# A change to a kernel

A Trainium2 kernel in Tile. Each change is traced through the code before it is run; then its result is given, and at the end why.

## The inputs

From the reference program:

~~~python
D_MODEL = 1024
BATCH = 1
SEQ = 256
DEPTH = 2
DEC_BATCH = 1
DEC_SEQ = 1024
PAST_LEN = 256
GRID_W = 64
N_EVEN = (DEPTH + 1) // 2
N_ODD = DEPTH // 2
EPS = 1e-6
CONV_K = 5
NH_A = 4
DK_A = 128
DV_A = 128
CHUNK_A = 64
A_QK = NH_A * DK_A
A_V = NH_A * DV_A
NH_B = 8
HP_B = 64
DSTATE = 128
NG_B = 2
R_B = NH_B // NG_B
CHUNK_B = 64
B_INNER = NH_B * HP_B
B_BC = NG_B * DSTATE
B_XBC = B_INNER + 2 * B_BC
EVEN_SIZES = (2 * A_QK, A_V, A_V, 2 * NH_A, 2 * NH_A, B_INNER, B_XBC, 2 * NH_B)
EVEN_IN = 2 * A_QK + 2 * A_V + 4 * NH_A + B_INNER + B_XBC + 2 * NH_B
EVEN_OUT = A_V + B_INNER
NH_C = 8
NKV_C = 2
G_C = NH_C // NKV_C
HD_C = 64
WINDOW = 128
QBLK = 128
NH_D = 8
Q_RANK = 256
KV_RANK = 128
NOPE_D = 64
ROPE_D = 32
V_D = 64
MLA_SCALE = (NOPE_D + ROPE_D) ** -0.5
ODD_SIZES = (NH_C * HD_C, NKV_C * HD_C, NKV_C * HD_C, Q_RANK, KV_RANK, ROPE_D)
ODD_IN = NH_C * HD_C + 2 * NKV_C * HD_C + Q_RANK + KV_RANK + ROPE_D
ODD_OUT = NH_C * HD_C + NH_D * V_D
D_FF = 4 * D_MODEL
~~~

The reference program's inputs, by name, type and shape:

~~~text
x_prompt: float32 [1, 256, 1024]
x_sample: float32 [1, 1024, 1024]
c: float32 [1, 1024]
state_mlstm_C: float32 [1, 1, 2, 4, 128, 128]
state_mlstm_n: float32 [1, 1, 2, 4, 128]
state_mlstm_m: float32 [1, 1, 2, 4]
state_ssd: float32 [1, 1, 2, 8, 64, 128]
cache_gqa_k: float32 [1, 1, 256, 2, 64]
cache_gqa_v: float32 [1, 1, 256, 2, 64]
cache_mla_ckv: float32 [1, 1, 256, 128]
cache_mla_kpe: float32 [1, 1, 256, 32]
c_ctx: float32 [1024]
w_ada: float32 [2, 1024, 6144]
b_ada: float32 [2, 6144]
norm_g: float32 [2, 4, 1024]
w_up: float32 [2, 1024, 4096]
w_down: float32 [2, 4096, 1024]
w_in_even: float32 [1, 1024, 3616]
conv_a_w: float32 [1, 5, 1024]
conv_a_b: float32 [1, 1024]
conv_b_w: float32 [1, 5, 1024]
conv_b_b: float32 [1, 1024]
gate_b: float32 [1, 16]
a_norm_w: float32 [1, 512]
dt_bias: float32 [1, 2, 8]
a_log: float32 [1, 2, 8]
d_skip: float32 [1, 8]
b_norm_w: float32 [1, 512]
w_out_even: float32 [1, 1024, 1024]
w_in_odd: float32 [1, 1024, 1184]
sink: float32 [1, 8]
q_a_norm: float32 [1, 256]
kv_a_norm: float32 [1, 128]
w_q_b: float32 [1, 256, 768]
w_kv_b: float32 [1, 128, 1024]
w_out_odd: float32 [1, 1024, 1024]
~~~

## The kernel

This version passes the check below. Parts that the changes do not touch are left out, as marked.

~~~python
from contextlib import ExitStack, contextmanager
from itertools import chain, count, cycle, islice
import numpy as np
import concourse.bass as bass
import concourse.tile as tile
from concourse import mybir
F32 = mybir.dt.float32
F32R = mybir.dt.float32r
BF16 = mybir.dt.bfloat16
I32 = mybir.dt.int32
AF = mybir.ActivationFunctionType
ALU = mybir.AluOpType
AX = mybir.AxisListType
P = 128
D = 1024
KD = 8
NT = 10
# ... lines 18 to 48 left out
FILLS = ((),(),((0,2),),(),((0,3),(0,4)))
# ... lines 50 to 64 left out
PRE = 2
# ... lines 66 to 82 left out
def host_constants():
# ... lines 84 to 92 left out
    c["rep"] = np.repeat(np.eye(8, dtype=np.float32), NT, axis=1)
# ... lines 94 to 103 left out
class Net:
    def __init__(self, ctx, tc, a, o, k, dump=None):
# ... lines 106 to 108 left out
        self.act, self.open, self.slots = None, [], []
        self.dram = ctx.enter_context(tc.tile_pool(name="dram", bufs=1, space=DRAM))
        nc = self.nc
        c = self.const
        self.ident = c.tile([P, P], F32, name="ident")
        nc.sync.dma_start(self.ident, k["ident"])
        self.selc = c.tile([P, 2], F32, name="selc")
        nc.sync.dma_start(self.selc, k["selc"])
        self.mhalf = c.tile([P, NT], F32, name="mhalf")
        nc.vector.memset(self.mhalf, -0.5)
        self.fold = c.tile([P, 32], F32, name="fold")
        nc.vector.tensor_reduce(self.fold, self.ident.rearrange("p (r c) -> p c r", r=4), AX.X, ALU.add)
        self.A = {}
        self.B = {}
        for l in range(2):
            for i in range(2):
                self.A[l, i] = c.tile([P, KD, 2], F32, name=f"A{l}{i}")
                self.B[l, i] = c.tile([P, KD, 2], F32, name=f"B{l}{i}")
        self.grow = {(l, i): self.dram.tile([2, D], F32, name=f"grow{l}{i}") for l in range(2) for i in range(2)}
        self.xres = [self.dram.tile([T, D], F32, name=f"xres{i}") for i in range(3)]
    def pool(self, name, bufs=1, psum=False, side=None):
# ... lines 130 to 143 left out
    def leave(self, n):
        for _ in range(n):
# ... lines 146 to 149 left out
    def slot(self, i, q, dtype=F32R):
        return self.slots[i].tile([P, D], dtype, tag=f"w{q}{i}", name=f"w{q}{i}", bufs=1)
    def pair(self, i):
        return [self.slot(i, q) for q in "hl"]
    def x_in(self, stage, t):
        if stage == 0:
# ... lines 156 to 158 left out
        return self.xres[stage - 1][t * P:(t + 1) * P, :]
    def x_out(self, stage, t):
        if stage == 3:
# ... lines 162 to 164 left out
        return self.xres[stage][t * P:(t + 1) * P, :]
# ... lines 166 to 170 left out
            rh, rl = R(k)
            mm(ps, lh, rh, start=first and j == 0, stop=False)
            mm(ps, lh, rl, start=False, stop=False)
            mm(ps, ll, rh, start=False, stop=last and j == n - 1)
    def split(self, raw, hi, lo):
        self.nc.scalar.copy(hi, raw)
        self.nc.vector.tensor_tensor(lo, raw, hi.bitcast(F32), ALU.subtract)
    def rsqrt(self, pool, ss, n, scale, eps=EPS):
        nc = self.nc
        v, r = (pool.tile([P, n], F32, tag="rs%d_%s" % (n if n > 2 else 2, q), name="rs_" + q, bufs=4 if n < NT else None) for q in "vr")
        nc.gpsimd.tensor_scalar(v, ss, scale, eps, ALU.mult, ALU.add)
        nc.gpsimd.tensor_tensor(r, v, self.mhalf[:, 0:n], ALU.pow)
        return r
    def setup_ada(self):
        nc, c = self.nc, self.const
        with self.pool("adas") as sp, self.pool("adaps", psum=True) as pp:
            self.cs = c.tile([P, KD, 32], F32, name="cs")
            nc.vector.memset(self.cs, 0.0)
            cc = sp.tile([P, KD, 2], F32, name="cc")
# ... lines 190 to 196 left out
            ng = sp.tile([20, D], F32, name="ng")
# ... lines 198 to 205 left out
    def ada(self, *args):
        for _ in self.ada_steps(*args):
            pass
    def ada_steps(self, l, j, raw, pp, ptag="mm", pbufs=None, acc=None, turn=None, ahead=1):
# ... lines 210 to 215 left out
        def load(k, o, f):
# ... lines 217 to 219 left out
            (nc.sync, nc.gpsimd, nc.scalar)[AQ if acc else 0].dma_start(w3, self.a["w_ada"][l, k * P:(k + m) * P, j * D + o:j * D + o + f].rearrange("(k p) f -> p k f", p=P))
# ... lines 221 to 247 left out
        if acc:
            y = acc()
            f = y.shape[1] // 2
            todo, got = [(n, k) for n in range(D // f) for k in range(KD)], []
# ... lines 252 to 258 left out
            for n in range(D // f):
# ... lines 260 to 293 left out
    def hT(self, g):
        n = GROUPS[g][1]
        return [(self.act.tile([P, n], F32R, tag=f"hh{g}", name=f"hh{g}_{k}"),
                 self.act.tile([P, n], F32R, tag=f"hl{g}", name=f"hl{g}_{k}")) for k in range(KD)]
    def prenorm(self, x, sp, out=None):
        nc = self.nc
        ss = sp.tile([P, 1], F32, tag="ss", name="ss")
        junk = sp.tile([P, D], BF16, tag="junk", name="junk", bufs=1)
        nc.scalar.activation(junk, x, AF.Square, accum_out=ss)
        r = self.rsqrt(sp, ss, 1, 1.0 / D)
        nc.vector.tensor_scalar(out if out is not None else x, x, r, None, ALU.mult)
    def modulate(self, g, y, nxt, out, tmp, pp, tag="tp", bufs=None, share=()):
        nc = self.nc
        l, i = nxt
        o, n, s = GROUPS[g]
        out[g] = self.hT(g)
        for k in range(KD):
            ps = pp.tile([P, 512], F32, tag=tag, name="tp", bufs=bufs)
# ... lines 312 to 321 left out
    def first(self, raw, pp):
        nc = self.nc
        h, x = [None] * 3, {}
        with self.pool("m0", X0) as mp:
# ... lines 326 to 328 left out
            for g, (o, n, s) in enumerate(GROUPS):
                for t in range(o // P, (o + n) // P):
                    x[t] = mp.tile([P, D], F32, tag="x", name="x0")
                    nc.sync.dma_start(x[t], self.x_in(0, t))
                    self.prenorm(x[t], mp)
                for _ in self.modulate(g, x, (0, 0), h, tmp, pp, "n", 2, SHARE):
                    pass
        return h
    def load_G(self, l, i, tiles):
        for s in range(2):
            self.nc.sync.dma_start(tiles[s], self.grow[l, i][s:s + 1, :].to_broadcast([P, D]))
# ... lines 340 to 348 left out
    def mlp(self, l, h, stage, late, fills, odd=None):
        nc, pp, V, Gp = self.nc, self.pp, self.nc.vector, self.nc.gpsimd
# ... lines 351 to 356 left out
        tp = lambda name: pp.tile([P, 512], F32, tag="tp", name=name)
        dn = lambda name: pp.tile([P, D], F32, tag="dn", name=name)
# ... lines 359 to 374 left out
        def make(k):
# ... lines 376 to 403 left out
            if n == 7:
                R1[v] = self.slot(*HOME[v], F32)
                load_dn(R1[v], v, 1, 0)
        def begin():
            for v in range(4):
                R1[v] = self.slot(*HOME[v], F32)
                load_dn(R1[v], v, 0, 0)
            b = self.slot(5, "h", F32)[:, :512].rearrange("p (v u f) -> p v u f", v=2, u=2)
            for k in range(2):
                load_hid(k, self.slot(4, "hl"[k], F32).rearrange("p (u f) -> p u f", u=2), b[:, k])
            for k in range(2):
                make(k)
        with self.pool("mu", 1) as up:
# ... lines 417 to 445 left out
            def plain(g, w, X):
                n = GROUPS[g][1]
                for c in range(2):
                    ps = mm("ups") if g < 2 else tp("ups")
# ... lines 450 to 457 left out
            def sums(k):
                (b11, b21), (b12, b22) = [[[f32(z) for z in h[g][j]] for j in (k, k + 4)] for g in range(2)]
                t, r1, r2 = [tmp() for _ in range(3)]
# ... lines 461 to 476 left out
            drain(late(tmp))
            t4 += [z for q in "hl" for z in halves(self.slot(5, q, F32))]
            w1 = [self.load(self.up_rows(l, 1, kk), self.pair(2 + kk), self.slot(6, "hl"[kk], F32)) for kk in range(2)]
# ... lines 480 to 484 left out
            def load_up(p):
                raws[p] = []
                for kk in range(2):
                    z = self.slot(6 - p % 2, "hl"[kk], F32).rearrange("p (k f) -> p k f", k=4)
                    nc.sync.dma_start(z, self.up_rows(l, p, kk))
                    raws[p].append(z)
            def units():
                ring = cycle([(i, q) for i in range(3) for q in "hl"][:5])
                load_up(NS)
                for p in range(NS, NP):
                    a11, a21 = [raws[p][0][:, :, c * P:(c + 1) * P] for c in range(2)]
                    a12, a22 = [raws[p][1][:, :, c * P:(c + 1) * P] for c in range(2)]
                    s = [self.slot(3, q, F32).rearrange("p (i k f) -> p i k f", i=2, k=4) for q in "hl"]
                    s1, s2, s3, s4 = [s[i // 2][:, i % 2] for i in range(4)]
                    adds = {0: (s1, a21, a22, add), 1: (s2, s1, a11, sub), 2: (s4, a12, s2, sub), 3: (s3, a11, a21, sub)}
                    for j, u in enumerate((a11, a12, a21, a22, s4, s2, s3, s1)):
# ... lines 501 to 504 left out
                        i, q = next(ring)
                        z = self.slot(i, q).rearrange("p (q k f) -> p q k f", q=2, k=4)
# ... lines 507 to 509 left out
            def unit(i):
                while len(ready) < min(i + 5, 8 * (NP - NS)):
                    ready.append(next(it))
# ... lines 513 to 524 left out
                T4.append([self.act.tile([P, 512], F32R, tag=f"h{q}1", name=f"t4{q}") for q in "hl"])
                self.split(t4[k], *T4[k])
            araw = cycle("hl")
            steps = (_ for f in fills[0] for _ in self.ada_steps(*f, lambda: self.slot(4, next(araw), F32), pp, "tp", None, lambda: self.slot(2, "l", F32), lambda: sx()[:, :512], 1))
            T1, T2, T3 = [[T[i, k] for k in range(4)] for i in (1, 2, 3)]
            for p in range(NS, NP):
# ... lines 531 to 536 stand in the diff
                nc.scalar.copy(s1, a)
                self.gemm4(d[:, :256], u, h[2][:4], True, False)
                u = unit(i + 1)
                self.gemm4(d[:, :256], u, h[2][4:], False, True)
                tiles(X, (0, 0), (1, 0))
                for g in range(2):
# ... lines 543 to 548 left out
                d = tp("d1")
# ... lines 550 to 555 left out
                next(steps, None)
# ... lines 557 to 559 left out
                if p == NP - 1:
                    for _ in steps:
# ... lines 562 to 567 left out
                next(steps, None)
                next(steps, None)
# ... lines 570 to 581 left out
        H = (9, 4, 5, 6, 7), (8, 0, 1, 2, 3)
        cols = (4, 0, 1, 2, 3)
        nxt = None if last else (l + 1, 0)
        def go(it, n=1):
            for _ in range(n):
                next(it, None)
        self.open[self.ps_at].__exit__(None, None, None)
        with self.pool("my") as yp, self.pool("md") as dp, self.tc.manual_schedule(engines=IN_ORDER):
            y = {t: yp.tile([P, D], F32, tag=f"y{t}", name=f"y{t}") for t in H[0] + H[1]}
            C = {(r, n): [y[t][:, n * 512:(n + 1) * 512] for t in H[r]] for r in range(2) for n in range(2)}
            for v in range(4):
                R2[v] = self.slot((0, 2)[v // 2], "hl"[v % 2], F32)
            for v in range(4, 8):
                R2[v] = [self.act.tile([P, 512], F32, tag="hl0", name="r2") for _ in range(2)]
            for v in range(4, 8):
                R1[v] = self.slot(*HOME[v], F32)
                load_dn(R1[v], v, 0, 0)
            NK = 8 * len(names)
# ... lines 600 to 603 left out
            def traw():
                if flow:
                    k = flow.pop(0)
                    raws_t[k] = self.slot(1, "hl"[len(flow) % 2], F32)
# ... lines 608 to 612 left out
            with ExitStack() as es:
                pd = es.enter_context(self.pool("pd", 8, psum=True))
                bank = {}
                def mul(k, whole=None):
# ... lines 617 to 626 left out
                    if whole is not None:
# ... lines 628 to 659 left out
                        for i in range(5):
                            take(m, i)
                with self.pool("mu2") as u2:
                    U = [u2.tile([P, 512], F32, name=f"u2{i}") for i in range(5)]
                    steps = (_ for f in fills[1] for _ in self.ada_steps(*f, lambda: self.act.tile([P, 256], F32, tag="hl2", name="ada_w"), pd, "b", 8, lambda: dp.tile([P, 512], F32, tag="ada_y", name="ada_y", bufs=1), lambda: self.act.tile([P, 256], F32, tag="hl2", name="ada_z"), 3))
                    for k in range(32):
                        pair(k)
                        go(steps, pace(k))
                with self.pool("ms", 2) as sp:
                    tmp = lambda: sp.tile([P, 512], F32, tag="tmp", name="tmp", bufs=2)
                    st = lambda: sp.tile([P, 512], F32, tag="st", name="kvw_raw", bufs=2)
                    junk = lambda: sp.tile([P, D], BF16, tag="sj", name="junk", bufs=1)
                    xr = lambda: dp.tile([P, D], F32, tag="sa", name="xr", bufs=3)
# ... lines 673 to 679 stand in the diff
                            x = (2, "h"), (2, "l"), (3, "h"), (3, "l"), (0, "h")
                            f[5 + n] = self.close_last(t, y[t], G, lambda n=n: self.slot(*x[n], F32), stage, sp, junk, tmp)
                    def closes(w, lo, hi):
                        for n in (w, w - 1, w - 2):
                            if lo <= n < hi:
                                go(f[n], 2)
                    M0 = self.modulate(0, z, nxt, out, tmp, pd, "b", 8) if nxt else iter(())
                    wt = iter(())
                    if odd:
                        odd.h = out
                        wt = odd.kv_weights(self.order, lambda i: [self.slot(4, "hl"[i], F32)] if i < 2 else [st(), st()] if i < 3 else [xr()])
                    ends = [NK - 2, NK - 1] if last else [NK - 1]
                    for k in range(32, ends[0]):
                        pair(k)
                        go(steps, pace(k))
                        if k == 44:
                            go(steps, 99)
                        if k == 41:
                            G.extend(self.slot(6, q, F32) for q in "hl")
                            self.load_G(l, 1, G)
                        closes(k - 43, 0, 5)
# ... lines 701 to 708 left out
                    for i in range(5):
                        for k in ends:
                            mul(k, i)
                        take(LASTP, i)
                        if last:
                            go(f[5 + i])
# ... lines 715 to 721 stand in the diff
                    es.close()
                    self.open[self.ps_at] = self.pool("ps", 2, psum=True)
# ... lines 724 to 742 stand in the diff
    def out_w(self, w, k, pair, raw):
        self.nc.sync.dma_start(raw, w[k * P:(k + 1) * P, :])
        self.split(raw, *pair)
        self.Wo[k] = pair
    def out_x(self, src, k, raw):
# ... lines 748 to 759 left out
    def outproj(self, src, w, l, stage, ks, nx, fills=()):
# ... lines 761 to 766 left out
        pp = self.pp = self.enter(self.pool("ps", 2, psum=True))
        with self.pool("ow", 1) as wp, self.pool("oy", 6) as yp, self.pool("os") as sp:
            self.open_w(7 - len(self.slots))
            ring = lambda n, name: wp.tile([P, T], F32, tag="x", name=name, bufs=3)[:, :n]
            last = lambda q, dtype: wp.tile([P, D], dtype, tag="ow" + q, name="ow" + q, bufs=1)
            spare = {SPA[0]: lambda: last("h", F32), SPA[1]: lambda: last("l", F32), SPA[2]: lambda: self.slot(6, "h", F32)} if l else {}
            for i in range(KD):
                if i >= i0:
                    self.out_w(w, ks[i], self.pair(i) if i < 7 else [last(q, F32R) for q in "hl"],
                               spare[i]() if i in spare else ring(D, "ow_raw"))
# ... lines 777 to 779 left out
            G = [wp.tile([P, D], F32, name=f"G{s}") for s in range(2)]
            self.load_G(l, 0, G)
            tmp = lambda: sp.tile([P, 512], F32, tag="tmp", name="hf", bufs=3)
            junk = lambda: sp.tile([P, D], BF16, tag="junk", name="junk", bufs=1)
            y, mid, z = {}, {}, {}
            self.wu = []
            zt = lambda t: self.slot(5, "hl"[t % 2], F32) if t >= 8 else mid[t]
# ... lines 787 to 792 left out
            def start(t):
                if t == 2:
                    y[t] = [pp.tile([P, 512], F32, tag="mm", name=f"o{t}{q}") for q in range(2)]
                else:
                    y[t] = pp.tile([P, D], F32, tag="dn", name=f"o{t}")
                mid[t] = yp.tile([P, D], F32, tag="y", name="yt")
                return self.close((t,), y, mid, z, zt, stage, G, lambda: [ring(D, "xr")], False, sp, junk, (l, 1))
            m = [self.modulate(g, z, (l, 1), out, tmp, pp) for g in range(2)]
            steps = (_ for f in fills for _ in self.ada_steps(*f, tmp, pp, "tp"))
            with self.tc.manual_schedule(engines=IN_ORDER):
                c = [start(t) for t in range(3)]
                for i in range(KD + 4):
# ... lines 805 to 807 left out
                    if i >= KD:
                        next(c[0])
                first = ((0, 1), (1,), (0, 1), (2,), (1, 2), (1, 2), (2,), (1,)), ((3,), (2,), (3,), (2, 3), (), (3,), (3,), (3,))
                for t in range(3, NT):
                    c.append(start(t))
                    for i in range(KD):
                        product(t, i)
                        for q in first[t - 3][i] if t < 5 else (t - 1,) * (2, 0, 1, 0, 2, 0, 1 if t < 9 else 0, 0)[i]:
                            next(c[q])
                        if t < 5 and i in OSTEP:
                            next(steps, None)
                        if t == 4 and i == KD - 1:
                            for _ in steps:
                                pass
                        if t in (5, 9):
                            next(m[t // 8], None)
                        if t == 9 and i in (1, 3):
                            self.wu.append(self.load(self.up_rows(l, 0, i // 2), self.pair(i // 2), ring(D, "up_raw")))
                for t, n in ((9, 5), (8, 1), (9, 1)):
                    for _ in range(n):
                        next(c[t])
# ... lines 829 to 831 left out
    def load_x(self, stage, ts, xs):
        for t, x in zip(ts, xs):
            self.nc.sync.dma_start(x, self.x_in(stage, t))
    def close_last(self, t, y, G, x, stage, sp, junk, tmp):
        nc, V = self.nc, self.nc.vector
        h, g = self.halves(y), self.halves(G[t // 8])
        ss = sp.tile([P, 2], F32, tag="ssl", name="ssl", bufs=5)
        x = x()
        self.load_x(stage, (t,), (x,))
        nc.scalar.activation(junk()[:, :512], h[0], AF.Square, accum_out=ss[:, 0:1])
        V.tensor_tensor(h[0], h[0], g[0], ALU.mult)
        yield
        nc.scalar.activation(junk()[:, :512], h[1], AF.Square, accum_out=ss[:, 1:2])
        u = tmp()
        V.tensor_tensor(u, h[1], g[1], ALU.mult)
        yield
        nc.gpsimd.tensor_tensor(ss[:, 0:1], ss[:, 0:1], ss[:, 1:2], ALU.add)
        r = self.rsqrt(sp, ss[:, 0:1], 1, 1.0 / D)
        for q, a in zip(self.halves(x), (h[0], u)):
            V.scalar_tensor_tensor(q, a, r, q, ALU.mult, ALU.add)
        nc.sync.dma_start(self.x_out(stage, t), x)
        yield
    def close(self, ts, y, mid, z, zt, stage, G, xs, late, sp, junk, nxt, padd=()):
        nc, V, n = self.nc, self.nc.vector, len(ts)
        ss = sp.tile([P, 3, n], F32, tag="ss", name="ss", bufs=4)
        if not late:
            xs = xs()
            self.load_x(stage, ts, xs)
        for j, t in enumerate(ts):
            for q, part in enumerate(y[t] if isinstance(y[t], list) else [y[t]]):
                nc.scalar.activation(junk()[:, :part.shape[1]], part, AF.Square, accum_out=ss[:, 2 * q, j:j + 1])
            if isinstance(y[t], list):
                nc.gpsimd.tensor_tensor(ss[:, 0], ss[:, 0], ss[:, 2], ALU.add)
            yield
        if late:
            xs = xs()
            self.load_x(stage, ts, xs)
        r = self.rsqrt(sp, ss[:, 0], n, 1.0 / D)
        yield
        for j, t in enumerate(ts):
            if isinstance(y[t], list):
                for a, b, g in zip(self.halves(mid[t]), y[t], self.halves(G[t // 8])):
                    V.scalar_tensor_tensor(a, b, r[:, j:j + 1], g, ALU.mult, ALU.mult)
            else:
                V.scalar_tensor_tensor(mid[t], y[t], r[:, j:j + 1], G[t // 8], ALU.mult, ALU.mult)
            (nc.gpsimd if t in padd else V).tensor_tensor(xs[j], mid[t], xs[j], ALU.add)
            if nxt is None:
                nc.sync.dma_start(self.x_out(stage, t), xs[j])
            yield
        if nxt is not None:
            for j, t in enumerate(ts):
                nc.scalar.activation(junk(), xs[j], AF.Square, accum_out=ss[:, 1, j:j + 1])
            yield
            r = self.rsqrt(sp, ss[:, 1], n, 1.0 / D)
            for j, t in enumerate(ts):
                nc.sync.dma_start(self.x_out(stage, t), xs[j])
            yield
            for j, t in enumerate(ts):
                z[t] = zt(t)
                V.tensor_scalar(z[t], xs[j], r[:, j:j + 1], None, ALU.mult)
            yield
# ... lines 893 to 895 left out
class Even:
    def __init__(self, net):
        self.net, self.nc, self.tc, self.a, self.o = net, net.nc, net.tc, net.a, net.o
# ... lines 899 to 901 left out
        self.ends = d.tile([2, 2, 40], F32, name="ends")
# ... lines 903 to 905 left out
        self.zvd = d.tile([4, NT, P, 256], F32, name="zvd")
        self.ogd = d.tile([2, NT, P, 256], F32, name="ogd")
        self.yd = d.tile([2, NT, P, P], F32, name="yd")
        self.bcs = d.tile([2, 2, P, T], F32, name="bcs")
        self.mixo = d.tile([D, T], F32, name="mixo")
# ... lines 911 to 932 left out
    def give(self, *names):
# ... lines 934 to 936 left out
        if self.held and self.free:
            held, self.held = self.held, []
            u = self.take(held[0][0])
            for _, f in held:
                f(u)
    def channel(self, name, col, ck, keep=None):
# ... lines 943 to 947 left out
        def convolve(g, pre, u):
# ... lines 949 to 957 left out
            if g == 2 and keep is not None:
                nc.gpsimd.dma_start(keep, u)
        def run(W):
            hi, lo = W
            prev, u = None, None
            for g, (o, n, s) in enumerate(GROUPS):
# ... lines 964 to 982 left out
                if u is not None:
# ... lines 984 to 990 left out
    def setup(self, sp, pp, rp):
# ... lines 992 to 1004 left out
        rows = rp.tile([12, D], F32, name="cwrows")
# ... lines 1006 to 1009 left out
        ps = pp.tile([P, KD, 12], F32, tag="tp", name="cwps")
# ... lines 1011 to 1026 left out
        ps = pp.tile([P, 512], F32, tag="tp", name="acps")
# ... lines 1028 to 1063 left out
    def rows_mlstm(self, rp):
        nc, V = self.nc, self.nc.vector
        I, F = self.Z[:, 0], self.Z[:, 1]
        new = lambda name, n=P: rp.tile([104, n], F32, name=name)
        b, loc, ends, mp, nml = new("b"), new("loc"), new("ends", 2), new("mp", 1), new("nml", 1)
        for t in (b, loc, mp, nml):
            nc.gpsimd.memset(t, 0.0)
        for d, q in enumerate(HALF):
# ... lines 1072 to 1075 left out
            V.tensor_copy(ends[q, 0:1], b[q, end])
            V.tensor_copy(ends[q, 1:2], loc[q, end])
# ... lines 1078 to 1081 left out
        with nc.allow_non_contiguous_dma("small"):
            for d, q in enumerate(HALF):
                nc.sync.dma_start(self.ends[d].rearrange("q n -> n q"), ends[q])
            for d in range(2):
                nc.sync.dma_start(R[32 * d:32 * d + 4], self.ends[d].rearrange("q (h c) -> h q c", h=4))
# ... lines 1087 to 1121 left out
        ps = self.pp.tile([P, 512], F32, tag="tp", name="gtps")
# ... lines 1123 to 1125 left out
    def rows_ssd(self, rp):
# ... lines 1127 to 1143 left out
        for q, pair in enumerate(((ac, dt), (ws, ea))):
            ps = self.pp.tile([P, 512], F32, tag="tp", name="gsps")
# ... lines 1146 to 1152 left out
    def tokens(self, cols, sink):
# ... lines 1154 to 1166 left out
        def run(W):
            for t in range(NT):
# ... lines 1169 to 1195 left out
    def adas(self, fills, late=False):
        raw = lambda: self.raw([P, D])
        if late and PRE_RAW:
            raw = lambda: self.up.tile([P, 518], F32, tag="pre", name="ada_w", bufs=PB)[:, :512]
        return (_ for f in fills for _ in self.net.ada_steps(*f, raw, self.pp, "mm", 3))
    def mixed(self, item, steps, r):
        def run(W):
            n = 0
            for ok in item[1](W):
                yield ok
                n += ok
                if ok and n % r == 0:
                    for _ in steps:
# ... lines 1209 to 1211 left out
    def rest(self, steps):
        def run(_):
            for _ in steps:
                yield True
        return lambda: None, run
    def early(self, _):
        net = self.net
# ... lines 1219 to 1221 left out
        net.X, net.Wo, net.have = [net.hT(g) for g in range(3)], {}, set()
# ... lines 1223 to 1225 left out
        steps = self.adas(FILLS[3], True)
        for n, w in enumerate(self.last):
            if w is None:
                break
            yield True
            for _ in zip(range(LAST[n > 0]), steps):
                yield True
        for _ in steps:
# ... lines 1234 to 1244 left out
    def pull(self, n):
        for _ in range(n):
            if not next(self.work, False):
                return False
        return True
    def finish_items(self, n):
        while self.done < n:
            if self.pull(1) is False:
# ... lines 1253 to 1265 left out
    def chain(self, S, fin, w, cols, c):
        V = self.nc.vector
        for d in range(2):
            for st, order in enumerate(ORDERS[d]):
                for j, q in enumerate(order):
# ... lines 1271 to 1274 left out
                    elif st == 1:
# ... lines 1276 to 1280 left out
    def nxt(self, d, c, S, fin, w):
        for st, order in enumerate(ORDERS[d]):
            if c in order:
# ... lines 1284 to 1286 left out
                return fin[:, d, :w] if st == 1 else None
    def finish(self, y, r, unit, g, parts=None):
# ... lines 1289 to 1291 left out
        ps = self.pp.tile([P, 512], F32, tag="tp", name="fps")
# ... lines 1293 to 1306 left out
    def mlstm(self, h, X=None):
        nc, V, sp, pp = self.nc, self.nc.vector, self.sp, self.pp
# ... lines 1309 to 1311 left out
        v = own.tile([P, NT, 130], F32, tag="v", name="vx", bufs=VB)
        nc.gpsimd.memset(v[:, :, 128:130], 1.0)
        self.load_tok(v[:, :, 0:P], self.zvd[h], 1)
        C = [own.tile([P, NT, 130], F32, tag="C", name=f"C{d}", bufs=CB) for d in range(2)]
# ... lines 1316 to 1329 left out
        def state(c):
            pc = pp.tile([P, 2, 130], F32, tag="c", name="pc", bufs=1)
            dst = [self.nxt(d, c, C, fin, 129) for d in range(2)]
            for d in range(2):
                if dst[d] is not None:
                    nc.tensor.matmul(pc[:, d, 0:129], kw[c][:, d, :], v[:, c, 0:129], start=True, stop=True)
            for d in range(2):
                if dst[d] is not None:
# ... lines 1338 to 1355 left out
        def rows(c):
# ... lines 1357 to 1366 left out
            if c in (3, 7, 9):
# ... lines 1368 to 1371 left out
                self.sumsq(y, ss, ch)
                f = self.finish(y[:, ch], self.net.rsqrt(sp, ss[:, ch], ch.stop - ch.start, 1.0 / P, 4 * EPS), h, g, X and X[g][h])
                next(f)
                self.later(FIN if X is None else 1, lambda: next(f))
        yield START[1]
        for c in range(NT + 1):
            if c < NT:
# ... lines 1379 to 1390 left out
        y = self.u2.tile([P, NT, P], F32, tag="h", name="hA", bufs=2)
        ss = sp.tile([P, NT], F32, tag="ssA", name="ssA", bufs=2)
# ... lines 1393 to 1395 left out
        for c in range(NT + 1):
            if c < NT:
                if c + 2 < NT:
# ... lines 1399 to 1401 left out
            if c == NT - 1:
# ... lines 1403 to 1406 left out
    def sumsq(self, y, ss, chunks):
        junk = self.sp.tile([P, P], BF16, tag="junk", name="junk", bufs=1)
        for c in range(chunks.start, chunks.stop):
            self.nc.scalar.activation(junk, y[:, c, :], AF.Square, accum_out=ss[:, c:c + 1])
    def ssd(self, i):
        net = self.net
        nc, V, sp, pp = self.nc, self.nc.vector, self.sp, self.pp
# ... lines 1414 to 1421 left out
        S = [self.u2.tile([P, NT, P], F32, tag="C", name=f"S{d}", bufs=CB) for d in range(2)]
# ... lines 1423 to 1469 left out
        ss = sp.tile([P, NT], F32, tag="ssB", name="ssB", bufs=2)
# ... lines 1471 to 1522 left out
            ps = pp.tile([P, 512], F32, tag="tp", name="sfp")
# ... lines 1524 to 1557 left out
    def run(self, fills=((), (), (), ())):
        nc, net = self.nc, self.net
        self.wp = net.enter(net.pool("ew", EW, side="right"))
        with net.pool("eu") as self.up, net.pool("ec") as cp, net.pool("eps", 1, psum=True) as self.pp:
# ... lines 1562 to 1584 left out
            steps = self.adas(fills[2])
# ... lines 1586 to 1628 left out
class Gqa:
    def __init__(self, odd, t, kv, Q, og, sp, pp):
        self.odd, self.t, self.kv, self.Q, self.og, self.sp, self.pp = odd, t, kv, Q, og, sp, pp
# ... lines 1632 to 1640 left out
        self.tiles = len(self.blocks)
# ... lines 1642 to 1687 left out
            pair = self.odd.Pm.tile([P, 2, 640], F32, tag="P", name="Pm")
# ... lines 1689 to 1703 left out
        self.pt = self.pp.tile([P, 512], F32, tag="tp", name="ptp", bufs=2)
# ... lines 1705 to 1716 left out
    def close(self):
        nc, t = self.nc, self.t
        for j in range(2):
            nc.tensor.matmul(self.po[:, 1, j], self.R[:, 2 * j:2 * j + 2, :].rearrange("p a b -> p (a b)"), self.ident, start=True, stop=True)
        ob = self.og[:, 2 * self.kv:2 * self.kv + 2, :]
        nc.scalar.copy(ob, self.po[:, 0])
        nc.vector.tensor_tensor(ob, ob, self.po[:, 1], ALU.mult)
        if self.kv == 1:
            nc.sync.dma_start(self.odd.mixo[0:512, t * P:(t + 1) * P].rearrange("(c p) t -> p c t", p=P), self.og)
class Mla:
    def __init__(self, odd, h, t, ops, ob, sp, pp):
        self.odd, self.h, self.t, self.ops, self.ob, self.sp, self.pp = odd, h, t, ops, ob, sp, pp
# ... lines 1729 to 1731 left out
        self.tiles = 5 if self.big else 1
# ... lines 1733 to 1749 left out
                self.SB = self.pp.tile([P, 2, 256], F32, tag="tp", name="SC", bufs=2)
# ... lines 1751 to 1770 left out
                self.Pm[j] = self.odd.Pm.tile([P, 1280], F32, tag="P", name="Pmm")
# ... lines 1772 to 1784 left out
    def flip(self, i):
        self.pt = self.pp.tile([P, 512], F32, tag="tp", name="ptm", bufs=2)
# ... lines 1787 to 1792 left out
    def mix(self, i):
        if i == 0:
            tag = "po" if self.big else "tp"
# ... lines 1796 to 1799 left out
    def close(self):
        nc, po = self.nc, self.po
        for j in range(2):
            nc.tensor.matmul(po[0:64, 1, j], self.R[:, j, :], self.ident, start=True, stop=True)
        tmp = self.sp.tile([64, 2, P], F32, tag="og", name="mt", bufs=2)
        nc.scalar.copy(tmp, po[64:128, 0])
        nc.vector.tensor_tensor(tmp, tmp, po[0:64, 0], ALU.add)
        r = 64 * (self.h % 2)
        dst = self.ob[r:r + 64, self.t * P:(self.t + 2) * P].rearrange("p (j t) -> p j t", j=2)
        nc.vector.tensor_tensor(dst, tmp, po[0:64, 1], ALU.mult)
    def alone(self):
# ... lines 1811 to 1821 left out
        self.close()
        yield
def weave(nc, items, fill):
    act, dve = nc.scalar.copy, nc.vector.tensor_copy
    live, n = [], 0
    items = iter(items)
    while True:
        if n % 5 == 0:
            it = next(items, None)
            if it is not None:
                live.append((n, it))
        live = [(b, x) for b, x in live if n - b <= 12]
        if not live:
            break
        at = [(n - b, x) for b, x in live]
# ... lines 1837 to 1854 left out
        for d, x in at:
            if 0 <= d - 8 < x.tiles:
                x.mix(d - 8)
            if d - 8 == x.tiles - 1:
                x.close()
        fill(n)
        n += 1
KV_ORDER = (0, 1, 2, 3, 8, 9, 4, 5, 6, 7)
class Odd:
    def __init__(self, net):
        self.net, self.nc, self.tc, self.a, self.o = net, net.nc, net.tc, net.a, net.o
        self.W, self.ps = {}, {}
        d = net.dram
        self.qd = d.tile([NT, P, 8, P], F32, name="qd")
        self.qnd = d.tile([P, 2, T], F32, name="qnd")
        self.mixo = d.tile([D, T], F32, name="mixo1")
# ... lines 1871 to 1914 left out
        V, sp = V or self.nc.vector, self.sp
# ... lines 1916 to 1926 left out
    def keys(self, slot, k, ckv, kpe):
        nc, V, sp = self.nc, self.nc.vector, self.sp
        half = next(self.side)
        st = self.st[:, 512 * half:512 * half + 512].rearrange("p (a b c d) -> p a b c d", a=2, b=2, c=2)
        for q in range(2):
            nc.scalar.copy(st[:, 0, :, q, :], k)
            V.tensor_tensor(st[:, 1, :, q, :], k, st[:, 0, :, q, :].bitcast(F32), ALU.subtract)
# ... lines 1934 to 1939 left out
        sf = st.bitcast(F32)
# ... lines 1941 to 1944 left out
        ps2 = self.pp.tile([P, 512], F32, tag="tp", name="ktp2")
        nc.tensor.transpose(ps2[:, 0:P], pe.bitcast(F32).rearrange("p a b c -> p (a b c)"), self.net.ident)
        nc.tensor.transpose(ps2[:, P:2 * P], ckv, self.net.ident)
        for q in range(2):
            nc.scalar.copy(self.KST[q][:, :, slot * P:(slot + 1) * P], ps[:, q * 256:(q + 1) * 256].rearrange("p (j t) -> p j t", j=2))
        q = slice(slot * P, (slot + 1) * P)
# ... lines 1951 to 1954 left out
    def kv_sink(self, t, ps):
        nc, V, sp = self.nc, self.nc.vector, self.sp
# ... lines 1957 to 1959 left out
        slot = t if t < 8 else t + 2
        ss = sp.tile([P, 1], F32, tag="ss", name="ss", bufs=4)
        junk = sp.tile([P, P], BF16, tag="junk", name="junk", bufs=1)
        nc.scalar.activation(junk, kv[:, 256:384], AF.Square, accum_out=ss)
        r = self.net.rsqrt(sp, ss, 1, 1.0 / P)
        nc.gpsimd.tensor_copy(self.Vg[:, slot, :], kv[:, 128:256])
# ... lines 1966 to 1971 left out
        steps = self.keys(slot, k, ckv, kpe)
        next(steps)
# ... lines 1974 to 1981 left out
        next(steps)
        yield
    def context(self):
        nc, sp, a = self.nc, self.sp, self.a
# ... lines 1986 to 1992 left out
    def q_sink(self, t, ps):
        nc, V, sp = self.nc, self.nc.vector, self.sp
# ... lines 1995 to 1998 left out
        st = self.st.rearrange("p (h a b) -> p h a b", h=8, a=2)
        nc.scalar.copy(st[:, :, 0, :], q)
        V.tensor_tensor(st[:, :, 1, :], q, st[:, :, 0, :].bitcast(F32), ALU.subtract)
        yield
        sf = st.bitcast(F32)
        Q = sp.tile([P, 8, P], F32, tag="Q", name="Q", bufs=1)
        for j in range(2):
            pt = self.pp.tile([P, 512], F32, tag="tp", name="qtp", bufs=2)
# ... lines 2007 to 2011 left out
    def qa_steps(self, ts, sp, pp, tags=("qa", "qf", "tp")):
        nc, V = self.nc, self.nc.vector
        def flip(t, qa, qf, r):
            pt = pp.tile([P, 512], F32, tag="tp", name="qatp", bufs=2)
# ... lines 2016 to 2021 left out
        for t in ts:
# ... lines 2023 to 2028 left out
            ss = sp.tile([P, 1], F32, tag="ssq", name="ssq", bufs=2)
            qf = sp.tile([P, 256], F32, tag=tags[1], name="qf", bufs=2)
            nc.scalar.activation(qf, qa, AF.Square, accum_out=ss)
            r = self.net.rsqrt(sp, ss, 1, 1.0 / 256)
# ... lines 2033 to 2040 left out
    def mla_setup(self, sp, pp):
# ... lines 2042 to 2054 left out
        self.qrt = [[z[:, 0:4], z[:, 4:8]] for z in whole] + [[part([P, 4, 2, 32], q, 2) for q in "hl"] for t in range(4, NT)]
        self.Vm = [part([P, 512], "hl"[i % 2], 1, F32) for i in range(12)]
        kbv = [sp.tile([P, 8, 64], F32R, name=f"kbv{j}", bufs=1) for j in range(2)]
        for _ in range(SPLA[4]):
# ... lines 2059 to 2074 left out
        for _ in range(EMPTY):
            yield
        for sl in range(12):
            ps = pp.tile([P, 512], F32, tag="tp", name="vps", bufs=2)
# ... lines 2079 to 2083 left out
        for t in range(NT):
            ps = pp.tile([P, 512], F32, tag="tp", name="qrps", bufs=2)
# ... lines 2086 to 2099 left out
    def mla_head(self, h, sp, hp, pp):
        nc, V = self.nc, self.nc.vector
        own = lambda n, tag, i: (sp.tile(n, F32R, tag=tag, name="mo" + tag, bufs=1) if i % 2 else hp.tile(n, F32R, tag=tag, name="mh" + tag))
        if h % 2 == 0:
            self.Qn = own([P, 2, T], "KB", h // 2)
            for g, (o, n, s) in enumerate(GROUPS):
                ps = pp.tile([P, 512], F32, tag="tp", name="qnps", bufs=2)
# ... lines 2107 to 2116 left out
        for c in range(3):
            ps = pp.tile([P, 512], F32, tag="tp", name="knps", bufs=2)
# ... lines 2119 to 2124 left out
        for g, (o, n, s) in enumerate(GROUPS):
            q = slice(o, o + n)
            pr = pp.tile([P, 512], F32, tag="tp", name="qrtp", bufs=2)
# ... lines 2128 to 2134 left out
    def ahead(self):
        net, nc = self.net, self.nc
        net.leave(1)
        net.open_w(2)
        net.X, net.Wo, net.have = [net.hT(0), None, net.hT(2)], {}, set()
        with net.pool("of") as fp:
            copies = cycle(AHEAD)
            def part(src, hi, lo):
                raw = fp.tile([P, 512], F32, tag="raw", name="of_raw", bufs=6)
                nc.sync.dma_start(raw, src)
                c = next(copies)
# ... lines 2146 to 2149 left out
            for k in range(7):
                work.append((self.mixo[k * P:(k + 1) * P, 0:512], *net.X[0][k]))
                net.have.add((0, k))
                if k < 2:
                    net.Wo[k] = net.pair(k)
                    for q in (slice(0, 512), slice(512, D)):
                        work.append((self.a["w_out_odd"][0][k * P:(k + 1) * P, q], *[z[:, q] for z in net.Wo[k]]))
            parts = [part(*w) for w in work]
            for i in range(len(parts) + AH[1]):
                for it in parts[max(i - AH[1], 0):i - AH[1] + 1] if i >= AH[1] else []:
                    next(it, None)
                if i < len(parts):
                    next(parts[i])
                if i >= AH[2]:
                    yield
    def run(self, late):
        nc, net, a = self.nc, self.net, self.a
        pool = net.pool
        with pool("od", 1) as cp:
# ... lines 2169 to 2177 left out
            with pool("opt") as self.sp:
# ... lines 2179 to 2181 left out
                late = late(lambda: self.sp.tile([P, 512], F32, tag=next(tags), name="hf", bufs=1))
                halves = lambda: [self.sp.tile([P, 512], F32, tag=q, name="w_raw", bufs=1) for q in ("ropeq", "ropetq")]
                Q = lambda: [self.sp.tile([P, D], F32, tag="Q", name="w_raw", bufs=1)]
# ... lines 2185 to 2188 left out
                def go(it, n=1):
                    for _ in range(n):
                        next(it, None)
                with self.tc.manual_schedule(engines=PE_ONLY):
                    self.st = net.slot(6, "l")
                    self.rc = net.slot(6, "h", F32).rearrange("p (t q e) -> p t q e", t=8, q=2)
# ... lines 2195 to 2203 left out
                    S = [self.kv_sink(t, self.ps[i]) for i, t in enumerate(KV_ORDER[:4])]
# ... lines 2205 to 2216 left out
                    go(late, L8[0])
                    kv(4)
                    both(0)
                    go(late, L8[1])
                    kv(5)
                    go(late, L8[2])
# ... lines 2223 to 2264 left out
                    steps = self.qa_steps(KV_ORDER[:PRE], self.sp, self.pp, ("kv", "ckv", "mm"))
                    go(steps)
# ... lines 2267 to 2270 left out
                    for _ in steps:
# ... lines 2272 to 2274 left out
            with pool("om", 4) as self.Pm, pool("oa") as sp, pool("oap", psum=True) as pp:
# ... lines 2276 to 2286 left out
                def advance():
                    while rest and next(rest[0], 0) == 0:
# ... lines 2289 to 2308 left out
                def fill(n):
                    for _ in range((FILL if n >= 100 else GFILL)[n % 5]):
# ... lines 2311 to 2323 left out
        ("new_mla_kpe", (1, 1, 256, 32))]
def build(ctx, tc, a, o, k):
    net = Net(ctx, tc, a, o, k)
    net.open_act()
    net.setup_ada()
    e = Even(net)
# ... lines 2330 to 2336 stand in the diff
    net.leave(5)
_INS = ["x_prompt", "x_sample", "c", "state_mlstm_C", "state_mlstm_n", "state_mlstm_m", "state_ssd",
        "cache_gqa_k", "cache_gqa_v", "cache_mla_ckv", "cache_mla_kpe", "c_ctx", "w_ada", "b_ada", "norm_g",
        "w_up", "w_down", "w_in_even", "conv_a_w", "conv_a_b", "conv_b_w", "conv_b_b", "gate_b", "a_norm_w",
        "dt_bias", "a_log", "d_skip", "b_norm_w", "w_out_even", "w_in_odd", "sink", "q_a_norm", "kv_a_norm",
        "w_q_b", "w_kv_b", "w_out_odd"]
def kernel(**inputs):
# ... lines 2344 to 2359 left out
    return tuple(r.results[0][f"out_{name}"] for name, _ in OUTS)
~~~

## The check

Each version is built for the chip and then run in the instruction-level simulator with its race detector on. The run must end, and the outputs must be finite and agree with the reference within bounds. A version can fail by a data race, a semaphore race, a deadlock, NaN or inf, wrong values, a read of memory that it has not written, or a refusal by the build. The simulator fills memory that was never written with NaN and refuses most reads of bytes that still belong to an earlier tile. Tile gives a tile its slot at its first write; tiles of one tag take their slots in the order in which the code first writes them, while other ready work may be reordered; a deadlock over slots is found when the kernel is built.

## Change 1, to the kernel above

~~~diff
--- before.py
+++ after.py
@@ -531,6 +531,7 @@
                 i = 8 * (p - NS)
                 X = {}
                 u = unit(i)
+                next(steps, None)
                 a, d = mm("p1"), tp("d0")
                 self.gemm4(a, u, h[0][:4])
                 s1 = tmp()
@@ -673,7 +674,7 @@
                     early = cycle(((2, "h"), (2, "l"), (3, "h"), (3, "l")))
                     G, z = [], {}
                     zt = lambda t: self.slot(2 + t // 6, "hl"[t % 2], F32) if 4 <= t < 8 else y[t]
-                    f = [self.close((t,), y, y, z, zt, stage, G, lambda n=n: [self.slot(*next(early), F32) if n < 5 else xr()], False, sp, junk, nxt, H[1])
+                    f = [self.close((t,), y, y, z, zt, stage, G, lambda n=n: [self.slot(*next(early), F32) if n < 5 else xr() if n == 5 else yp.tile([P, D], F32, tag=f"y{n - 6}", name="xr")], False, sp, junk, nxt, H[1])
                          for n, t in enumerate(H[1] + H[0])]
                     if last:
                         for n, t in enumerate(H[0]):
@@ -715,7 +716,7 @@
                             if i:
                                 go(f[4 + i])
                             continue
-                        closes(5 + i, 5, 10)
+                        go(f[5 + i], 2)
                         if i == 0:
                             go(M0, 8)
                         go(wt)
@@ -724,19 +725,23 @@
                     pp = self.pp = self.open[self.ps_at].__enter__()
                     if odd:
                         M2 = self.modulate(2, z, nxt, out, tmp, pp)
-                        more = (_ for f in fills[2] for _ in self.ada_steps(*f, st, pp, "tp"))
+                        def tail(i):
+                            if i < 5:
+                                go(f[5 + i], 2)
+                            if i > 1:
+                                go(f[3 + i], 2)
                         go(wt)
                         odd.kv_product(0)
-                        go(M2, 4)
-                        closes(10, 5, 10)
+                        for i in range(3):
+                            tail(i)
                         odd.kv_product(1)
                         go(M2, 4)
-                        closes(11, 5, 10)
-                        go(more, 5)
+                        tail(3)
                         odd.kv_product(2)
-                        go(more, 5)
+                        go(M2, 4)
+                        for i in range(4, 7):
+                            tail(i)
                         odd.kv_product(3)
-                        go(more, 9)
                     for it in f:
                         go(it, 8)
         return out, lambda tmp: self.modulate(1, z, nxt, out, tmp, pp)
@@ -2330,7 +2335,7 @@
     e.run(FILLS)
     h, late = net.outproj(e.mixo, a["w_out_even"][0], 0, 0, EVEN_K, KD, OFILL)
     d = Odd(net)
-    h, late = net.mlp(0, h, 1, late, (((0, 5), (1, 0), (1, 1)), ((1, 2), (1, 3)), ((1, 4),)), d)
+    h, late = net.mlp(0, h, 1, late, (((0, 5), (1, 0), (1, 1), (1, 4)), ((1, 2), (1, 3))), d)
     d.run(late)
     h, late = net.outproj(d.mixo, a["w_out_odd"][0], 1, 2, range(KD), 0)
     net.mlp(1, h, 3, late, (((1, 5),), ()))
~~~

### Trace

1. Hunks in order.
- Hunk 1 adds `next(steps, None)` at the top of each `p` of the up product, after `u = unit(i)`. It touches slot 4 h/l, slot (2,"l"), and PSUM tag "tp".
- Hunk 2 changes the residual tile of closes n = 6..9 from `xr()` (tag "sa") to `yp` tags y0..y3.
- Hunk 3 changes the last-pair loop from `closes(5 + i, 5, 10)` to `go(f[5 + i], 2)`.
- Hunk 4 removes `more`, adds `tail(i)`, and reorders M2 around kv_product. It touches tags "ss", "rs2_v", "rs2_r", "sj", "tp".
- Hunk 5 moves ada (1,4) from fills[2] to fills[0].

2. Hunk 1 and hunk 5. Who still reads `fills[2]`? Only `more` did, and it is gone; the other readers are `fills[0]` and `fills[1]`, both present in the new tuple. The last layer passes two entries already. The ada accumulator is `self.slot(2, "l", F32)`. The unit ring is `[(i, q) for i in range(3) for q in "hl"][:5]`, which gives 0h, 0l, 1h, 1l, 2h, so 2l is not in it. The added call stands before `a, d = mm("p1"), tp("d0")`, so neither of this trip's tiles is written yet. At `p == NP - 1`, `for _ in steps:` drains what remains, so (1,4) is produced inside this phase. The body of ada_steps is left out; nothing printed contradicts the move.

3. Hunk 2. H[1] + H[0] is 8, 0, 1, 2, 3, 9, 4, 5, 6, 7. So n = 5 is token tile 9 on `xr()`, and n = 6..9 are tiles 4..7 on tags y0..y3. Pool "my" has one slot per tag, so the new y0 tile must wait for every access to the old y[0]. Who reads y[0] last? `zt(0)` is y[0], and M0 transposes z[0..3]. `go(M0, 8)` stands at i == 0, while f[6] opens at i == 1. If each k of modulate yields once (the lines are partly left out), all reads of y[0..3] come first in code. The late modulate(1) reads z[4..7], which are slots 2 and 3. M2 reads y[8] and y[9], whose tags are not reused. Shape and dtype are the same, [P, D] F32. In the last layer f[5..9] are replaced by close_last, and the lambdas are lazy, so they are never called there. No fault here.

4. Hunks 3 and 4, step counts. A close with nxt and one tile yields six times:
   - (1) load x and Square
   - (2) rsqrt
   - (3) mid and add
   - (4) Square into ss[:, 1]
   - (5) rsqrt of ss[:, 1] and store
   - (6) z

   Each tile therefore needs three `go(..., 2)`. New order:
   - i = 0..4: first pair for f5, f6, f7, f8, f9.
   - tail(0): f5 second. tail(1): f6 second. tail(2): f7 second, f5 third.
   - tail(3): f8 second, f6 third. tail(4): f9 second, f7 third. tail(5): f8 third. tail(6): f9 third.

   All are complete. M2 needs z[8] from f0 and z[9] from f5's third pair, which tail(2) gives before the first `go(M2, 4)`. The data order is right.

5. How many closes are open at once now, and does each tag have that many buffers? The old order was:
   - i = 0: f5.
   - i = 1: f6, f5.
   - i = 2: f7, f6, f5, where f5 ends.
   - i = 3: f8, f7, f6, where f6 ends.
   - i = 4: f9, f8, f7.

   At most three are open. The new order opens five, f5..f9, before f5's second pair in tail(0).

   `ss = sp.tile([P, 3, n], F32, tag="ss", name="ss", bufs=4)` is per close. Its first write is `nc.scalar.activation(junk()..., part, AF.Square, accum_out=ss[:, 2 * q, j:j + 1])` in step (1). Its last read is `r = self.rsqrt(sp, ss[:, 1], n, 1.0 / D)` in step (5). So f5, f6, f7, f8 hold the four slots, and f9's ss at i = 4 is the fifth.

6. Can f5's ss be released before f9's Square? Its remaining accessors are the Square of tail(0), on ScalarE, and the gpsimd tensor_scalar of tail(2). Both stand later in the code. The block is under `manual_schedule(engines=IN_ORDER)`. The contents of IN_ORDER are left out. If ScalarE is in it, f9's Square waits on a ScalarE instruction queued behind it. If gpsimd is in it, f9's first rsqrt waits for f9's Square, and f5's second rsqrt stands behind that on gpsimd.

7. Could reordering save it if neither engine is in the list? Both Squares also write a `junk()` tile of tag "sj" with bufs=1, and tiles of one tag are first written in code order. f9's junk (i = 4) precedes f5's second junk (tail(0)). So f5's second Square cannot go before f9's Square, f9's Square needs f5's ss slot, and that slot needs f5's second Square. The same loop exists through tag rs2_v. The cycle closes on every schedule. Layer 0 reaches it, because `nxt` is (1, 0) and the last-layer branch with `continue` is not taken.

8. Tag rs2_r is also short by one, with `bufs=4 if n < NT` and five r tiles before tail(0) reads the first. The reader of f5's r is VectorE's scalar_tensor_tensor, which does not depend on f9, so this alone would only stall gpsimd. It does not add a cycle.

9. Remaining places. The last layer's closes f5..f9 use tag "ssl" with `bufs=5` and are not changed. Its f0..f4 still go through the three-wide `closes(k - 43, 0, 5)`. M2 and the kv products use the new PSUM pool. kv_product's lines are left out, but its order relative to M2 changes only by M2's later placement. Tag "sa" has fewer users than before. No race was found.

10. Weighing. The slot cycle over "ss" is certain, and the build meets it before any run; the remaining doubts rest on unseen lines. The forecast is a deadlock over slots: f9's statistics tile needs the fifth buffer of a tag of four, while the release of the first depends on work ordered behind it.

Verdict before the run: it deadlocks (chance of passing: 4 in 100).

### Result

The version deadlocked.

~~~text
DeadlockException: Deadlock detected!
Tile wh6_17345 (needed by I-17346, InstDMACopy from kernel.py::2200) is waiting for a slot of tag 'wh6' (without tag= or offset=, a tile's tag is its name) of pool 'wt4' (bufs=1); all of that tag's slots are held by wh6_16089.
Tile ss_17084 (needed by I-17088, InstActivation from kernel.py::867) is waiting for a slot of tag 'ss' (without tag= or offset=, a tile's tag is its name) of pool 'ms' (bufs=4); all of that tag's slots are held by ss_17010, ss_17032, ss_17052, ss_17068.
If the tiles on a line above must be live at the same time, raise bufs= for their tag or give some of them another tag.
  line 2362, in kernel: with tile.TileContext(nc) as tc, ExitStack() as ctx:
~~~

## Trying a fix

Step 5 found it: ss_17084, needed by I-17088, is f9's; ss_17010, ss_17032, ss_17052 and ss_17068 are those of f5 to f8 in pool 'ms'. The wh6 line is likely a consequence. Opening f9 after f5's third pair needs no extra buffer.

~~~diff
--- before.py
+++ after.py
@@ -717,5 +717,6 @@
                                 go(f[4 + i])
                             continue
-                        go(f[5 + i], 2)
+                        if i < 4:
+                            go(f[5 + i], 2)
                         if i == 0:
                             go(M0, 8)
@@ -735,4 +736,5 @@
                         for i in range(3):
                             tail(i)
+                        go(f[9], 2)
                         odd.kv_product(1)
                         go(M2, 4)
~~~

At most four closes are then open: `tail(2)` ends f5's use of `ss` before f9's first Square. Each later `rs2_r` tile waits only for a read that stands earlier in the code. f9 still gets three pairs, the last in `tail(6)`, and no buffer is added. The risk left is a second fault in the moved ada or the reused y0 to y3, which rest partly on left-out lines; it looks small. Chance of passing: 86 in 100.

The patched version passed the check.

The run confirms that four buffers of `ss` suffice once f9 opens after f5 is done, and no second fault showed; nothing was run on a chip. The patch cures the fault for the check. It gives up f9's opening in the last-pair loop: its load, Square and first rsqrt now follow `odd.kv_product(0)`. The moved ada and reused y0 to y3 passed only together with the rest.

## Why change 1 failed

The deciding rule is Tile's: a slot is taken at first write, and tiles of one tag are first written in code order. It is a rule of the builder, not of the chip. Before the change, `closes(5 + i, 5, 10)` protected these lines: it finished f5 at i = 2, before f8 and f9 opened, so at most three closes were live against `bufs=4`.

On a chip. The build stops while the instructions are being ordered, so no program exists and nothing reaches a chip.

The trace in hindsight. The forecast was right, and steps 5 and 7 decided it.

The recounts in steps 4 and 5 hold: three pairs per close, f5's third in `tail(2)`, and at most three open before the change.

Step 6 rested on the unseen contents of IN_ORDER; step 7 made it unnecessary. Step 3 assumed one yield per k, and step 2 relied on the unseen ada_steps. Step 8's claim that `rs2_r` "alone would only stall gpsimd" rested on unseen `kv_product` lines and was not run. In the patched version the shortage that it counted is gone: the fifth r tile is asked for after `tail(0)` has read the first. The pass clears the other hunks, taken together, for the simulator.

To carry over. When a change opens more generators before the first one is advanced, count the tiles of each tag live from first write to last use against `bufs`. Where they exceed it, check for each held slot of the tag whether an instruction that must run before that slot is free has to wait for the one that asks for the new slot: for example through data, through an engine kept in code order, or through a tag, whatever its `bufs`, whose tiles are first written in code order.
